# A change to a kernel

A Trainium2 kernel in Tile for eight cores. Each change is traced through the code before it is run; then its result is given, and at the end why.

## The inputs

From the reference program:

~~~python
D_MODEL = 1024
BATCH = 1
SEQ = 512
DEPTH = 2
GRID_W = 64
CTX_LEN = 256
E_CONV = 768
CONV_WIDTH = 31
E_FOURIER = 512
FOURIER_GROUPS = 4
E_REC = 768
REC_HEADS = 6
REC_KEY = E_REC // REC_HEADS
REC_VAL = E_REC // REC_HEADS
CHUNK = 32
N_BRANCH = 3
EPS = 1e-6
K_MAX = 1.0 - 1e-6
_SPLIT_SIZES = (E_CONV, E_CONV, E_CONV,
                E_FOURIER, E_FOURIER,
                E_REC, E_REC, E_REC, E_REC, E_REC,
                N_BRANCH * D_MODEL)
D_IN = 3 * E_CONV + 2 * E_FOURIER + 5 * E_REC + N_BRANCH * D_MODEL
kernel_name = "hybrid_conv_fourier_hgrn2_dit_block"
_drawn_inputs = setup_float32
def setup_float32(seed: int = 0) -> dict:
    key = jax.random.key(0)
    ks = jax.random.split(key, 24)
    def nrm(k, shape, scale):
        return jax.random.normal(k, shape, jnp.float32) * scale
    return {
        "x": nrm(ks[0], (BATCH, SEQ, D_MODEL), 1.0),
        "c": nrm(ks[1], (BATCH, D_MODEL), 1.0),
        "ctx": nrm(ks[2], (BATCH, CTX_LEN, D_MODEL), 1.0),
        "c_ctx": nrm(ks[3], (D_MODEL,), 1.0),
        "w_ada": nrm(ks[4], (DEPTH, D_MODEL, 3 * D_MODEL), 0.5 * D_MODEL ** -0.5),
        "b_ada": nrm(ks[5], (DEPTH, 3 * D_MODEL), 0.02),
        "norm_g": 1.0 + nrm(ks[6], (DEPTH, D_MODEL), 0.02),
        "w_in": nrm(ks[7], (DEPTH, D_MODEL, D_IN), D_MODEL ** -0.5),
        "conv_w": nrm(ks[8], (DEPTH, CONV_WIDTH, 1, E_CONV), CONV_WIDTH ** -0.5),
        "conv_b": nrm(ks[9], (DEPTH, E_CONV), 0.02),
        "conv_ln_g": 1.0 + nrm(ks[10], (DEPTH, E_CONV), 0.02),
        "conv_ln_b": nrm(ks[11], (DEPTH, E_CONV), 0.02),
        "rec_lb": nrm(ks[12], (2, DEPTH, E_REC), 0.5),
        "rec_norm_g": 1.0 + nrm(ks[13], (DEPTH, E_REC), 0.02),
        "w_pa": nrm(ks[14], (DEPTH, E_CONV, D_MODEL), E_CONV ** -0.5),
        "w_pb": nrm(ks[15], (DEPTH, E_FOURIER, D_MODEL), E_FOURIER ** -0.5),
        "w_pc": nrm(ks[16], (DEPTH, E_REC, D_MODEL), E_REC ** -0.5),
        "w_out": nrm(ks[17], (DEPTH, D_MODEL, D_MODEL), D_MODEL ** -0.5),
        "final_g": 1.0 + nrm(ks[18], (D_MODEL,), 0.02),
    }
def setup_float32(seed=0):
    import zlib
    import numpy as np
    out = dict(_drawn_inputs(seed))
    spreads = {}
    factors = {'ctx': 8.0,
     'c_ctx': 8.0,
     'b_ada': 3.797,
     'norm_g': 7.487,
     'conv_b': 8.0,
     'conv_ln_g': 21.452,
     'conv_ln_b': 23.277,
     'rec_lb': 2.737,
     'rec_norm_g': 8.0,
     'final_g': 8.497}
    for name, (base, spread) in spreads.items():
        noise = np.random.default_rng([zlib.crc32(name.encode()), seed]).standard_normal(out[name].shape)
        drawn = base * np.exp(spread * noise) if base else spread * noise
        out[name] = __import__('jax').numpy.asarray(drawn.astype(out[name].dtype))
    for name, factor in factors.items():
        out[name] = (out[name] * factor).astype(out[name].dtype)
    return out
def setup_inputs():
    return {k: jnp.asarray(v).astype(jnp.bfloat16) for k, v in setup_float32(0).items()}
~~~

## The kernel

This version passes the check below. Parts that the changes do not touch are left out, as marked.

~~~python
import math
import ml_dtypes
import numpy as np
import concourse.bass as bass
from concourse import mybir
FP = mybir.dt.float32
BF = mybir.dt.bfloat16
U16 = mybir.dt.uint16
AF = mybir.ActivationFunctionType
OP = mybir.AluOpType
GROUPS = [list(range(8))]
EPS = 1e-6
LN_FMIN = float(math.log(1.0 - float(np.float32(1.0 - 1e-6))))
NEG_LN_KMAX = float(-math.log(float(np.float32(1.0 - 1e-6))))
A_VAL, A_GATE, A_Z, B_U, B_Z, Q_, FF, FB, I_, C_Z, GATES = (
    0, 768, 1536, 2304, 2816, 3328, 4096, 4864, 5632, 6400, 7168)
def input_shard_spec():
    all8 = ("core_a", "core_b", "hbm")
    return {
        "w_ada": (None, None, all8),
        "b_ada": (None, all8),
        "conv_w": (None, None, None, all8),
        "conv_b": (None, all8),
    }
def _tables():
    bf = ml_dtypes.bfloat16
    quarter = 256
# ... lines 28 to 32 left out
    emb = np.concatenate([
        np.broadcast_to(emb_r[:, None, :], (8, 64, 512)),
        np.broadcast_to(emb_c[None], (8, 64, 512))], -1).reshape(512, 1024).astype(np.float32)
    def dft(n):
        k = np.arange(n)
        ang = 2.0 * np.pi * ((k[:, None] * k[None, :]) % n) / n
        return np.cos(ang) / np.sqrt(n), np.sin(ang) / np.sqrt(n)
# ... lines 40 to 48 left out
    same = (s // 32) == (t // 32)
# ... lines 50 to 53 left out
    mm = np.stack([cf & ~rf, cf & rf, cb & ~rb, cb & rb]).astype(np.uint16)
# ... lines 55 to 57 left out
def kernel(tc, ins, outs):
    nc = tc.nc
    V, S, G, T = nc.vector, nc.scalar, nc.gpsimd, nc.tensor
# ... lines 61 to 66 left out
    with ExitStack() as es:
        cp = es.enter_context(tc.sbuf_pool(name="cp", bufs=1))
        wp = es.enter_context(tc.sbuf_pool(name="wp", bufs=1))
        s0p = tc.sbuf_pool(name="s0p", bufs=1)
        su = s0p.__enter__()
        ps = es.enter_context(tc.psum_pool(name="ps", bufs=1))
        def P_mm(dt=FP):
            return ps.tile([128, 1024 if dt == FP else 2048], dt, tag="mm", bufs=2, name="mm")
        def P_rc(dt=FP):
            return ps.tile([128, 1024 if dt == FP else 2048], dt, tag="rc", bufs=2, name="rc")
        def gather(dst, src, nm, pat, ns=5000):
            with tc.collective(replica_groups=GROUPS, shared_outs=[dst], sems=1, stream=nm) as cc:
                (recv,) = cc.sems
                inc = cc.remote_dma_broadcast_einops(dst, src, remote_sem=recv, repeat=pat)
                cc.wait_inc(recv, inc, acquire=[dst], expected_ns=ns)
        xo = su.tile([96, 1024], BF, tag="xo", name="xo")
        nc.sync.dma_start(out=xo[0:64, :], in_=ins["x"][0][bass.ds(pid * 64, 64), :])
        nc.sync.dma_start(out=xo[64:96, :], in_=ins["ctx"][0][bass.ds(pid * 32, 32), :])
        ident = cp.tile([128, 128], BF, name="ident")
        nc.scalar.dma_start(out=ident[:], in_=tab["ident"][:, :])
        cin = su.tile([16, 128], BF, name="cin")
        nc.scalar.dma_start(out=cin[0:8, :], in_=ins["c"][0, :].rearrange("(a p) -> a p", p=128))
        nc.scalar.dma_start(out=cin[8:16, :], in_=ins["c_ctx"][:].rearrange("(a p) -> a p", p=128))
        wada = [su.tile([128, 8, 384], BF, name="wada0", tag="wada0"),
                wp.tile([128, 8, 384], BF, name="wada1", tag="w_pc")]
        embo = su.tile([128, 8, 64], FP, tag="embo", name="embo")
        nc.sync.dma_start(out=embo[:], in_=tab["embT"][bass.ds(pid, 1), :, :].rearrange("o p (k t) -> (o p) k t", t=64))
        nc.sync.dma_start(out=wada[0][:], in_=ins["w_ada"][0].rearrange("(k p) n -> p k n", p=128))
        prmA = su.tile([32, 128], BF, name="prmA")
# ... lines 96 to 98 left out
        ones_m = cp.tile([128, 128], BF, name="ones_m")
        V.memset(ones_m[:], 1.0 / 1024.0)
        eps_t = cp.tile([128, 1], FP, name="eps_t")
# ... lines 102 to 104 left out
        cT = su.tile([128, 16], FP, name="cT")
        V.tensor_copy(cT[:], c_p[:, 0:16])
        cth = su.tile([128, 16], FP, name="cth")
        last_tanh = S.activation(cth[:], cT[:], AF.Tanh, scale=0.5)
        cs2 = su.tile([128, 16], FP, name="cs2")
        V.scalar_tensor_tensor(cs2[:], cth[:], 1.0, cT[:], OP.add, OP.mult)
        csl = cp.tile([128, 8, 2], BF, name="csl")
# ... lines 112 to 114 left out
        prA = cp.tile([128, 32], FP, name="prA")
        V.tensor_copy(prA[:], prA_p[:, 0:32])
        modT = [cp.tile([128, 8, 6], FP, name=f"modT{l}") for l in range(2)]
        def do_mod(l):
            mp = P_rc()
            for o in range(3):
                for k in range(8):
                    T.matmul(mp[:, 2 * o:2 * o + 2], lhsT=wada[l][:, k, 128 * o:128 * o + 128], rhs=csl[:, k, :],
                             start=(k == 0), stop=(k == 7), skip_group_check=True)
            ms_ = cp.tile([128, 6], FP, name=f"modsh{l}")
            V.tensor_tensor(ms_[:].rearrange("p (o v) -> p o v", v=2), mp[:, 0:6].rearrange("p (o v) -> p o v", v=2),
                            prA[:, 3 * l:3 * l + 3].unsqueeze(2).to_broadcast([128, 3, 2]), OP.add)
            gather(modT[l][:], ms_[:], f"mod{l}", "R p f -> S p R f")
        def mod_vecs(l):
            mv = modT[l][:].rearrange("p r (o v) -> p (r o) v", v=2)
            g = cp.tile([128, 8, 2], FP, name=f"g{l}")
            V.scalar_tensor_tensor(g[:], mv[:, 8:16, :], 1.0,
                                   prA[:, 6 + 8 * l:14 + 8 * l].unsqueeze(2).to_broadcast([128, 8, 2]), OP.add, OP.mult)
            return g, mv[:, 0:8, :], mv[:, 16:24, :]
# ... lines 134 to 137 left out
        xT = cp.tile([128, 8, 96], FP, name="xT")
        S.copy(xT[:, :, 64:96], xpv[:, :, 64:96])
        V.tensor_tensor(xT[:, :, 0:64], xpv[:, :, 0:64], embo[:], OP.add)
        hT = [cp.tile([128, 8, 2, 96], BF, name=f"hT{i}") for i in range(4)]
        msx_last = [None]
        def mean_square(sqs):
            mp = P_rc()
            for i, (t, n) in enumerate(sqs):
                for j in range(n):
                    m_ = T.matmul(mp[:, 0:96], lhsT=ones_m[:], rhs=t[:, j, :], start=(i == 0 and j == 0),
                             stop=(i == len(sqs) - 1 and j == n - 1))
            msx_last[0] = getattr(m_, "ins", m_)
            return mp
        sq0 = su.tile([128, 8, 96], BF, tag="sq0", name="sq0")
# ... lines 152 to 155 left out
        rs0 = su.tile([128, 96], FP, name="rs0")
# ... lines 157 to 160 left out
        xn0 = [su.tile([128, 2, 96], BF, name=f"xn0{i}") for i in range(4)]
# ... lines 162 to 165 left out
        MT = [("ff", [(FF + head * 128, 128)]), ("fb", [(FB + head * 128, 128)]), ("q", [(Q_ + head * 128, 128)]),
# ... lines 167 to 171 left out
        def load_win(l, res, sel_, after=None):
            d_ = None
            for nm, parts in MT[sel_]:
                t = wp.tile([128, 8, 128], BF, tag="wi", bufs=6, name=f"wi_{nm}{l}")
                if after is not None:
                    V.tensor_copy(t[0:1, 0, 0:1], after)
                    after = None
                o = 0
                for off, wd in parts:
                    d_ = nc.sync.dma_start(out=t[:, :, o:o + wd],
                                           in_=w_in[l][:, bass.ds(off, wd)].rearrange("(k p) n -> p k n", p=128))
                    o += wd
                res[nm] = t[:, :, 0:o]
            return d_
        win = {}
        load_win(0, win, slice(0, 2))
        prm = su.tile([128, 128], BF, name="prm")
        V.memset(prm[:], 0.0)
        nc.sync.dma_start(out=prm[0:62, 0:96], in_=ins["conv_w"][:, :, 0, :].rearrange("l w c -> (l w) c"))
        nc.sync.dma_start(out=prm[62:64, 0:96], in_=ins["conv_b"][:, :])
        for l in range(2):
            for g in range(3):
                nc.sync.dma_start(out=prm[31 * l + 8 * g:31 * l + 8 * g + 7, 96:128], in_=ins["conv_w"][l, 24:31, 0, 32 * g:32 * g + 32])
        nc.sync.dma_start(out=prm[64:80, 0:96], in_=ins["conv_ln_g"][:, :].rearrange("l (k p) -> (l k) p", p=96))
        nc.sync.dma_start(out=prm[80:96, 0:96], in_=ins["conv_ln_b"][:, :].rearrange("l (k p) -> (l k) p", p=96))
        nc.sync.dma_start(out=prm[96:100, :], in_=ins["rec_lb"].rearrange("d l c -> (d l) c")[:, bass.ds(head * 128, 128)])
        nc.sync.dma_start(out=prm[100:102, :], in_=ins["rec_norm_g"][:, bass.ds(head * 128, 128)])
        es.enter_context(tc.manual_schedule(engines={mybir.EngineType.SP}))
        dq = load_win(0, win, slice(2, 3), hT[0][0:1, 0, 0, 0:1])
        te = cp.tile([128, 128], BF, name="te")
        mask = cp.tile([128, 4, 128], U16, name="mask")
        identf = cp.tile([128, 128], FP, name="identf")
# ... lines 204 to 217 left out
        dg = cp.tile([128, 24, 96], BF, name="dg")
        G.memset(dg[96:128].bitcast(FP), 0.0)
        def make_dg(E, l):
            E.tensor_tensor(dg[0:96, :, :], ident[0:96, 0:96].unsqueeze(1).to_broadcast([96, 24, 96]),
                            prmT[0:96, 31 * l:31 * l + 24].unsqueeze(2).to_broadcast([96, 24, 96]), OP.mult)
            for g in range(3):
                E.tensor_tensor(dg[96:128, 8 * g:8 * g + 8, 32 * g:32 * g + 32],
                                ident[96:128, 96:128].unsqueeze(1).to_broadcast([32, 8, 32]),
                                prmT[96:128, 31 * l + 8 * g:31 * l + 8 * g + 8].unsqueeze(2).to_broadcast([32, 8, 32]), OP.mult)
        with tc.issue_after(getattr(aff_v, "ins", aff_v)), tc.issue_after(getattr(aff_s, "ins", aff_s)):
            prmT_p = P_rc(BF)
            T.transpose(prmT_p[:, 0:128], prm[:], ident[:])
            prmT = cp.tile([128, 128], FP, name="prmT")
            V.tensor_scalar(prmT[:, 0:62], prmT_p[:, 0:62], 0.5, None, OP.mult)
            V.tensor_copy(prmT[:, 62:128], prmT_p[:, 62:128])
            dlt = cp.tile([128, 2], FP, name="dlt")
            lbv = prmT[:, 96:100].rearrange("p (d l) -> p d l", l=2)
            V.tensor_tensor(dlt[:], lbv[:, :, 1], lbv[:, :, 0], OP.subtract)
            V.tensor_scalar(dlt[:], dlt[:], 40.0, -80.0, OP.min, OP.max)
            ed = cp.tile([128, 2], FP, name="ed")
            S.activation(ed[:], dlt[:], AF.Exp)
            nl1 = cp.tile([128, 2], FP, name="nl1")
            S.activation(nl1[:], ed[:], AF.Ln, bias=1.0)
            lb1 = cp.tile([128, 2], FP, name="lb1")
            V.tensor_tensor(lb1[:], dlt[:], nl1[:], OP.subtract)
            S.activation(lb1[:], lb1[:], AF.Exp)
        make_dg(G, 0)
        def load_mix(l, after=None):
            pa = wp.tile([96, 8, 1024], BF, tag="w_pa", name=f"w_pa{l}")
            pb = wp.tile([128, 8, 1024], BF, tag="w_pb", name=f"w_pb{l}")
            pc = wp.tile([128, 6, 1024], BF, tag="w_pc", name=f"w_pc{l}")
            if after is not None:
                for t in (pa, pb, pc):
                    V.tensor_copy(t[0:1, 0, 0:1], after)
            nc.sync.dma_start(out=pb[0:64], in_=ins["w_pb"][l].rearrange("(k p) n -> p k n", p=64))
            nc.sync.dma_start(out=pa[:], in_=ins["w_pa"][l].rearrange("(k p) n -> p k n", p=96))
            nc.sync.dma_start(out=pc[:], in_=ins["w_pc"][l].rearrange("(k p) n -> p k n", p=128))
            return pa, pb, pc
        ones_ln = cp.tile([96, 96], BF, name="ones_ln")
        V.memset(ones_ln[:], 1.0)
        ones_r = cp.tile([128, 128], BF, name="ones_r")
        V.memset(ones_r[:], 1.0 / 128.0)
        rmask = cp.tile([128, 768], BF, name="rmask")
        V.memset(rmask[:], 1.0)
        V.memset(rmask[:].rearrange("p (n c) -> p n c", c=128)[:, :, 0:1], 0.0)
        ux = cp.tile([128, 3, 542], BF, name="ux")
        uc = cp.tile([128, 3, 286], BF, name="uc")
        G.memset(ux[:].bitcast(FP), 0.0)
        G.memset(uc[:].bitcast(FP), 0.0)
        KB = [cp.tile([128, 4, 24, 32], BF, name=f"KB{d}") for d in range(2)]
        KR = [cp.tile([128, 24, 32], BF, name=f"KR{d}") for d in range(2)]
        K64 = [cp.tile([128, 6, 128], BF, name=f"K64{d}") for d in range(2)]
        K32 = [cp.tile([128, 6, 256], BF, name=f"K32{d}") for d in range(2)]
        Asb = [cp.tile([128, 6, 128], BF, name=f"Asb{d}") for d in range(2)]
# ... lines 272 to 278 left out
        last_nat = [None]
        def proj_nat(w, wd, l, psum, ctx=True):
            for k in range(8):
                h_ = hT[k // 2][:, :, k % 2, :]
                m_ = T.matmul(psum[0:wd, 0:512], lhsT=w[:, k, :], rhs=h_[:, :, 0:64], start=(k == 0), stop=(k == 7))
                if ctx:
                    m_ = T.matmul(psum[0:wd, 512:768], lhsT=w[:, k, :], rhs=h_[:, :, 64:96], start=(k == 0), stop=(k == 7))
            last_nat[0] = getattr(m_, "ins", m_)
        last_pe = [None]
        def proj_own(w, wd, l, psum):
            for k in range(8):
                h_ = hT[k // 2][:, :, k % 2, :]
                if l == 0:
                    for hh in range(2):
                        mm_ = T.matmul(psum[0:wd, 512 * hh:512 * hh + 384], lhsT=w[:, k], rhs=h_[:, 4 * hh:4 * hh + 4, :],
                                 start=(k == 0), stop=(k == 7))
                else:
                    mm_ = T.matmul(psum[0:wd, 0:512], lhsT=w[:, k], rhs=h_[:, :, 0:64], start=(k == 0), stop=(k == 7))
            last_pe[0] = getattr(mm_, "ins", mm_)
        def own_view(psum, wd, l):
            if l == 0:
                return psum[0:wd, :].rearrange("p (h c) -> p h c", h=2)[:, :, 0:384].rearrange("p h (r t) -> p h r t", t=96)
            return psum[0:wd, 0:512].rearrange("p (h r t) -> p h r t", h=2, t=64)
        def load_tab(l, after=None):
            t5 = sp.tile([128, 2, 4, 512], BF, tag="t5", name=f"t5{l}")
            t2 = sp.tile([128, 2, 2, 256], BF, tag="t2", name="t2") if l == 0 else None
            if after is not None:
                V.tensor_copy(t5[0:1, 0, 0, 0:1], after)
            for k in range(2):
                nc.sync.dma_start(out=t5[:, k], in_=tab["t5"][k].rearrange("(a p) t -> p a t", p=128))
            if l == 0:
                for k in range(2):
                    nc.sync.dma_start(out=t2[:, k], in_=tab["t2"][k].rearrange("(a p) t -> p a t", p=128))
            return t5, t2
        def layer(l, win, mixw, tabs, hook=None):
            t5, t2 = tabs
            nt = 96 if l == 0 else 64
            nch = 6 if l == 0 else 4
            NT = 768 if l == 0 else 512
            bufA = sp.tile([128, 8, 2, 96], BF, tag="bufA", name=f"bufA{l}")
            bufB = sp.tile([64, 8, 96], BF, tag="bufB", name=f"bufB{l}")
            bufG = sp.tile([128, 8, 3, 96], BF, tag="bufG", name=f"bufG{l}")
            rA = sp.tile([128, 8, 2, 96], BF, tag="rA", name=f"rA{l}")
            rB = sp.tile([64, 8, 96], BF, tag="rB", name=f"rB{l}")
            rG = sp.tile([128, 8, 3, 96], BF, tag="rG", name=f"rG{l}")
            rC = sp.tile([128, 8, 96], BF, tag="rC", name=f"rC{l}")
            def a2a(dst, src, nm):
                with tc.collective(replica_groups=GROUPS, shared_outs=[dst], sems=1, stream=nm) as cc:
                    (recv,) = cc.sems
                    pat = "R p S f -> S p R f" if len(src.shape) == 3 else "R p S a f -> S p R a f"
                    inc = cc.remote_dma_broadcast_einops(dst, src, remote_sem=recv, rearrange=pat)
                    cc.wait_inc(recv, inc, acquire=[dst], expected_ns=4500)
            zc, E, ab, cc_, Bd, decd = {}, {}, {}, {}, {}, {}
            for d, nm in enumerate(("ff", "fb")):
                zp = P_mm()
                proj_nat(win[nm], 128, l, zp)
                z = sp.tile([128, 768], FP, tag=f"z{d}", name="z")
                e = sp.tile([128, 768], FP, tag=f"e{d}", name="e")
# ... lines 337 to 343 left out
            q = sp.tile([128, 768], BF, tag="q", name="q")
# ... lines 345 to 348 left out
            v = sp.tile([128, 6, 128], BF, tag="v", name="v")
            vp = P_mm()
            proj_nat(win["v"], 128, l, vp)
            vT = sp.tile([128, 768], BF, tag="keT", name="vT")
            with tc.high_priority():
                S.copy(vT[:], vp[:, 0:768])
            vq = P_rc(BF)
            for n in range(6):
                T.transpose(vq[:, 128 * n:128 * n + 128], vT[:, 128 * n:128 * n + 128], ident[:])
            V.tensor_copy(v[:].rearrange("p n c -> p (n c)"), vq[:, 0:768])
            for d in range(2):
                fwd = d == 0
                Lg, u = E[d], zc[d]
                l1 = sp.tile([128, 24, 32], FP, tag="tmp", name="tmp", bufs=3)[:].rearrange("p a b -> p (a b)")
                ln_ = S.activation(l1, E[d][:], AF.Ln, bias=1.0)
                (V if d == 0 else G).tensor_tensor(u[:], zc[d][:], l1, OP.add)
                if l == 0:
                    V.tensor_scalar(Lg[:], l1, -1.0, LN_FMIN, OP.mult, OP.max)
                else:
                    ln_ = S.activation(E[d][:], E[d][:], AF.Ln, scale=lb1[:, d:d + 1], bias=1.0)
                    V.tensor_tensor(Lg[:], E[d][:], l1, OP.subtract)
                    V.tensor_scalar(Lg[:], Lg[:], LN_FMIN, None, OP.max)
# ... lines 371 to 373 left out
                b = sp.tile([128, 768], FP, tag=f"b{d}", name="b")
                V.tensor_tensor_scan(b[:], rmask[:], Lg[:], 0.0, OP.mult, OP.add)
                B = sp.tile([128, 6], FP, tag=f"B{d}", name="B")
# ... lines 377 to 382 left out
                dec = sp.tile([128, 6], FP, tag=f"dec{d}", name="dec")
# ... lines 384 to 387 left out
            sb = sp.tile([96, 8, 96], BF, tag="sqya", bufs=1, name="sb")[0:64].rearrange("p r t -> p (r t)")
            with tc.high_priority():
                tg = sp.tile([128, 768], FP, tag="f", bufs=3, name="tg")
# ... lines 391 to 394 left out
            with tc.high_priority():
                bu = sp.tile([128, 768], BF, tag="czs", name="bu")
# ... lines 397 to 412 left out
            for d in range(2):
# ... lines 414 to 418 left out
                ke = sp.tile([128, 6, 128], BF, tag="eq", name="ke", bufs=2)
                if fwd:
                    tmp = sp.tile([128, 24, 32], FP, tag="tmp", name="tmp", bufs=3)
# ... lines 422 to 429 left out
                keT = sp.tile([128, 6, 128], BF, tag="keT", name="keT")
# ... lines 431 to 439 left out
                stb = sp.tile([128, 6, 128], BF, tag=f"stb{d}", name="stb")
                prev = None
                before = {}
                for n in order[:-1]:
                    stt[n] = sp.tile([128, 128], FP, tag=f"st{d}", name="st", bufs=2)
# ... lines 445 to 452 left out
                qi = sp.tile([128, 6, 128], BF, tag=f"qi{d}", name="qi")
                eq = sp.tile([128, 768], BF, tag="eq", name="eq", bufs=2)
# ... lines 455 to 457 left out
                else:
                    tmp = sp.tile([128, 24, 32], FP, tag="tmp", name="tmp", bufs=3)
# ... lines 460 to 466 left out
                tmp = sp.tile([128, 24, 32], FP, tag="tmp", name="tmp", bufs=3)
# ... lines 468 to 472 left out
                q64 = sp.tile([128, 6, 64], BF, tag="q64", name="q64")
                eq = sp.tile([128, 768], BF, tag="eq", name="eq", bufs=2)
# ... lines 475 to 483 left out
                tmp = sp.tile([128, 24, 32], FP, tag="tmp", name="tmp", bufs=3)
# ... lines 485 to 491 left out
                q32 = sp.tile([128, 12, 32], BF, tag="q32", name="q32")
                eq = sp.tile([128, 768], BF, tag="eq", name="eq", bufs=2)
# ... lines 494 to 499 left out
                tmp = sp.tile([128, 24, 32], FP, tag="tmp", name="tmp", bufs=3)
                tv = tmp[:].rearrange("p a b -> p (a b)").rearrange("p (m c) -> p m c", c=8)
                G.tensor_tensor(tv[:, 0:n96], a96[:, 0:n96], a96[:, 0:n96, rb:rb + 1].to_broadcast([128, n96, 8]), OP.subtract)
                eq = sp.tile([128, 768], BF, tag="eq", name="eq", bufs=2)
                S.activation(eq[:, 0:NT], tmp[:].rearrange("p a b -> p (a b)")[:, 0:NT], AF.Exp)
                qb = sp.tile([128, 768], BF, tag="qb", name="qb")
# ... lines 506 to 508 left out
                for i in range(4):
# ... lines 510 to 512 left out
                    tmp = sp.tile([128, 24, 32], FP, tag="tmp", name="tmp", bufs=3)
# ... lines 514 to 558 left out
            with tc.high_priority():
                ucs = sp.tile([128, 6, 128], BF, tag="m", bufs=2, name="ucs")
# ... lines 561 to 578 left out
            with tc.high_priority():
                th = sp.tile([128, 768], FP, tag="f", bufs=3, name="th")
# ... lines 581 to 602 left out
            poA = sp.tile([128, 4, 1024], BF, tag="t5", name=f"w_poA{l}")
            wo = ins["w_out"][l].rearrange("(k p) n -> p k n", p=128)
            nc.sync.dma_start(out=poA[:], in_=wo[:, 0:4, :])
            a2a(rB[:, :, 0:nt], bufB[:, :, 0:nt], "B")
            czs = sp.tile([128, 768], BF, tag="czs", name="czs")
            czp = P_mm()
            proj_nat(win["cz"], 128, l, czp, ctx=(l == 0))
            with tc.high_priority():
                cth_ = sp.tile([128, 768], FP, tag="f", bufs=3, name="cth_")
                S.activation(cth_[:, 0:NT], czp[:, 0:NT], AF.Tanh, scale=0.5)
                V.scalar_tensor_tensor(czs[:, 0:NT], cth_[:, 0:NT], 1.0, czp[:, 0:NT], OP.add, OP.mult)
            op_ = P_rc()
            for n in range(nch):
                o = op_[:, 128 * n:128 * n + 128]
                todo = []
                for d in range(2):
                    todo.append((v[:, n, :], Asb[d][:, n, :]))
                    stb, qi, before = un[d]
                    if before[n] is not None:
                        todo.append((stb[:, before[n], :], qi[:, n, :]))
                for i, (a_, b_) in enumerate(todo):
                    T.matmul(o, lhsT=a_, rhs=b_, start=(i == 0), stop=(i == len(todo) - 1), skip_group_check=True)
            osq = sp.tile([128, 768], BF, tag="eq", bufs=2, name="osq")
            sqa = S.activation(osq[:, 0:NT], op_[:, 0:NT], AF.Square)
            with tc.issue_after(getattr(sqa, "ins", sqa)):
                S.preload_act_table_set("natural_log_exp_and_others")
            oz = sp.tile([128, 768], FP, tag="z0", name="oz")
            V.tensor_tensor(oz[:, 0:NT], op_[:, 0:NT], czs[:, 0:NT], OP.mult)
            mp = P_rc()
            T.matmul(mp[:, 0:512], lhsT=ones_r[:], rhs=osq[:, 0:512], start=True, stop=True)
            if l == 0:
                T.matmul(mp[:, 512:768], lhsT=ones_r[:], rhs=osq[:, 512:768], start=True, stop=True)
            rs = sp.tile([128, 768], FP, tag="e0", name="rs")
            S.activation(rs[:, 0:NT], mp[:, 0:NT], AF.Ln, bias=eps_t[:])
            S.activation(rs[:, 0:NT], rs[:, 0:NT], AF.Exp, scale=-0.5)
            def gate_tile(j):
                p = P_mm()
                proj_own(win[f"g{j}"], 128, l, p)
                with tc.high_priority():
                    S.copy(bufG[:, :, j, 0:nt].rearrange("p (h r) t -> p h r t", h=2), own_view(p, 128, l))
            gate_tile(0)
            mu = P_rc()
            with tc.issue_after(last_pe[0]):
                for r in range(8):
                    mm_ = T.matmul(mu[0:96, 0:nt], lhsT=ones_ln[:], rhs=rA[0:96, r, 0, 0:nt], start=(r == 0), stop=(r == 7))
            mus = sp.tile([96, 96], FP, tag="mus", name="mus")
            V.tensor_scalar(mus[:, 0:nt], mu[0:96, 0:nt], 1.0 / 768.0, None, OP.mult)
            xc = sp.tile([128, 768], FP, tag="f", bufs=3, name="xc")[0:96].rearrange("p (r t) -> p r t", t=96)
            xcs = V.tensor_tensor(xc[:, :, 0:nt], rA[0:96, :, 0, 0:nt], mus[:, 0:nt].unsqueeze(1).to_broadcast([96, 8, nt]), OP.subtract)
            sq = sp.tile([96, 8, 96], BF, tag="sqya", bufs=1, name="sq")
            with tc.issue_after(getattr(xcs, "ins", xcs)):
                rg = prmT[:, 100 + l:101 + l]
                bufC = sp.tile([128, 8, 96], BF, tag="qi1", name=f"bufC{l}")
                V.scalar_tensor_tensor(bufC[:, :, 0:64], oz[:, 0:512].rearrange("p (r t) -> p r t", t=64), rg,
                                       rs[:, 0:512].rearrange("p (r t) -> p r t", t=64), OP.mult, OP.mult)
                if l == 0:
                    V.scalar_tensor_tensor(bufC[:, :, 64:96], oz[:, 512:768].rearrange("p (r t) -> p r t", t=32), rg,
                                           rs[:, 512:768].rearrange("p (r t) -> p r t", t=32), OP.mult, OP.mult)
                a2a(rC[:, :, 0:nt], bufC[:, :, 0:nt], "C")
            S.activation(sq[:, :, 0:nt], xc[:, :, 0:nt], AF.Square)
            with tc.issue_after(getattr(mm_, "ins", mm_)):
                gate_tile(1)
            var = P_rc()
            with tc.issue_after(last_pe[0]):
                for r in range(8):
                    mv_ = T.matmul(var[0:96, 0:nt], lhsT=ones_ln[:], rhs=sq[:, r, 0:nt], start=(r == 0), stop=(r == 7))
            rst = sp.tile([96, 96], FP, tag="rst", name="rst")
            S.activation(rst[:, 0:nt], var[0:96, 0:nt], AF.Ln, scale=1.0 / 768.0, bias=eps_t[0:96])
            S.activation(rst[:, 0:nt], rst[:, 0:nt], AF.Exp, scale=-0.5)
            V.tensor_tensor(xc[:, :, 0:nt], xc[:, :, 0:nt], rst[:, 0:nt].unsqueeze(1).to_broadcast([96, 8, nt]), OP.mult)
            for r in range(8):
                V.tensor_scalar(xc[:, r, 0:nt], xc[:, r, 0:nt], prmT[0:96, 64 + 8 * l + r:65 + 8 * l + r],
                                prmT[0:96, 80 + 8 * l + r:81 + 8 * l + r], OP.mult, OP.add)
            tl = sp.tile([128, 768], FP, tag="f", bufs=3, name="tl")[0:96].rearrange("p (r t) -> p r t", t=96)
            ln_tanh = S.activation(tl[:, :, 0:nt], xc[:, :, 0:nt], AF.Tanh, scale=0.5)
            V.tensor_tensor(xc[:, :, 0:nt], xc[:, :, 0:nt], rA[0:96, :, 1, 0:nt], OP.mult)
            ya = sp.tile([96, 8, 96], BF, tag="sqya", bufs=1, name="ya")
            V.scalar_tensor_tensor(ya[:, :, 0:nt], tl[:, :, 0:nt], 1.0, xc[:, :, 0:nt], OP.add, OP.mult)
            with tc.issue_after(getattr(mv_, "ins", mv_)):
                gate_tile(2)
            if hook is not None:
                hook()
            a2a(rG[:, :, :, 0:nt], bufG[:, :, :, 0:nt], "Gt")
            def gview(br):
                return rG[:, :, :, 0:nt].rearrange("p r j t -> p (r j) t")[:, 8 * br:8 * br + 8, :]
            gth = {}
            for br in (1, 2, 0):
                gth[br] = sp.tile([128, 8, 96], BF, tag=("czs", "stb0", "stb1")[br], name="gth")
                gt_ = S.activation(gth[br][:, :, 0:nt], gview(br), AF.Tanh, scale=0.5)
            def branch(kt, lhs, rhs, br):
                m = sp.tile([128, 8, 96], BF, tag="m", bufs=2, name="m")
                for hh in range(2):
                    yp = (P_mm if hh == 0 else P_rc)()
                    yv = yp[:, 0:4 * nt].rearrange("p (j t) -> p j t", t=nt)
                    for j in range(4):
                        for r in range(kt):
                            T.matmul(yv[:, j, :], lhsT=lhs(r, 4 * hh + j), rhs=rhs(r), start=(r == 0), stop=(r == kt - 1), skip_group_check=True)
                    V.scalar_tensor_tensor(m[:, 4 * hh:4 * hh + 4, 0:nt], gth[br][:, 4 * hh:4 * hh + 4, 0:nt], 1.0, yv, OP.add, OP.mult)
                return m
            js = lambda w: (lambda r, j: w[:, r, 128 * j:128 * j + 128])
            mb_ = branch(8, js(pb[0:64]), lambda r: rB[:, r, 0:nt], 1)
            poB = wp.tile([128, 4, 1024], BF, tag="w_pb", name=f"w_poB{l}")
            nc.sync.dma_start(out=poB[:], in_=wo[:, 4:8, :])
            def po(k):
                return (poA if k < 4 else poB)[:, k % 4, :]
            mc_ = branch(6, js(pc), lambda r: rC[:, r, 0:nt], 2)
            V.tensor_tensor(mb_[:, :, 0:nt], mc_[:, :, 0:nt], mb_[:, :, 0:nt], OP.add)
            ma_ = branch(8, js(pa), lambda r: ya[:, r, 0:nt], 0)
            yT = sp.tile([128, 8, 96], BF, tag="keT", name="yT")
            for hh in range(2):
                hs = slice(4 * hh, 4 * hh + 4)
                V.scalar_tensor_tensor(yT[:, hs, 0:nt], ma_[:, hs, 0:nt], 0.5, mb_[:, hs, 0:nt], OP.mult, OP.add)
            with tc.issue_after(getattr(ln_tanh, "ins", ln_tanh)), tc.issue_after(getattr(gt_, "ins", gt_)):
                S.preload_act_table_set("natural_log_exp_and_others")
            ow = [P_mm(), P_mm(), P_rc()]
            if l == 0:
                t1 = sp.tile([128, 768], FP, tag="e1", name="t1")[:].rearrange("p (j t) -> p j t", t=96)
                xg = sp.tile([128, 768], FP, tag="z0", name="xg")[:].rearrange("p (j t) -> p j t", t=96)
                sqx = sp.tile([128, 768], BF, tag="q", name="sqx")[:].rearrange("p (j t) -> p j t", t=96)
# ... lines 722 to 737 left out
                rsx = sp.tile([128, 96], FP, tag="mus", name="rsx")
                S.activation(rsx[:], msx[:, 0:96], AF.Ln, bias=eps_t[:])
                ex_ = S.activation(rsx[:], rsx[:], AF.Exp, scale=-0.5)
                hwn = sp.tile([128, 8, 96], BF, tag="qi0", name="hown")
                for pi in range(4):
                    hs = slice(2 * pi, 2 * pi + 2)
                    V.tensor_tensor(xg[:, hs, :], xg[:, hs, :], rsx[:].unsqueeze(1).to_broadcast([128, 2, 96]), OP.mult)
                    for vv, sl, n_ in streams:
                        hw_ = V.tensor_tensor(hwn[:, hs, sl], xg[:, hs, sl], s1[:, hs, vv:vv + 1].to_broadcast([128, 2, n_]), OP.add)
                    gather(hT[pi][:], hwn[:, hs, :], f"H{pi}", "R p k t -> S p R k t")
                with tc.issue_after(msx_last[0]), tc.issue_after(getattr(ex_, "ins", ex_)), tc.issue_after(getattr(hw_, "ins", hw_)):
                    xr_p = P_mm()
                    for k in range(8):
                        T.transpose(xr_p[0:64, 128 * k:128 * k + 128], xT[:, k, 0:64], identf[:])
                    xrow = [sp.tile([64, 512], FP, tag=("t2", "xrow")[i], name="xrow") for i in range(2)]
                    for i in range(2):
                        S.copy(xrow[i][:], xr_p[0:64, 512 * i:512 * i + 512])
                    gcol = sp.tile([128, 8, 64], BF, tag="qb", name="gcol")
                    V.tensor_scalar(gcol[:], gate1[:, :, 0:1].to_broadcast([128, 8, 64]), 0.25, None, OP.mult)
                    gr_p = P_mm()
                    for k in range(8):
                        T.matmul(gr_p[0:64, 128 * k:128 * k + 128], lhsT=gcol[:, k, :], rhs=ident[:], start=True, stop=True, skip_group_check=True)
                    gt1 = sp.tile([64, 1024], BF, tag="gt1", name="gt1")
                    S.copy(gt1[:], gr_p[0:64, :])
                nxt["xrow"], nxt["gt1"] = xrow, gt1
            else:
                xrow, gt1 = nxt["xrow"], nxt["gt1"]
                fg = wp.tile([64, 1024], BF, tag="wi", bufs=6, name="fg")
                nc.sync.dma_start(out=fg[:], in_=ins["final_g"][:].partition_broadcast(64))
                ssx = sp.tile([64, 5], FP, tag="ssx", name="ssx")
                xfg = [sp.tile([128, 768], FP, tag="f", bufs=3, name="xfg")[0:64, 0:512] for _ in range(2)]
                for pi, (c0, c1) in enumerate(((0, 512), (512, 768), (768, 1024))):
                    n_, hh = c1 - c0, c0 // 512
                    xr_ = xrow[hh][:, c0 % 512:c0 % 512 + n_]
                    for j in range(8):
                        T.matmul(ow[pi][0:64, 0:n_], lhsT=yT[:, j, 0:64], rhs=po(j)[:, c0:c1], start=(j == 0), stop=(j == 7))
                    tx = sp.tile([128, 24, 32], FP, tag="tmp", bufs=3, name="tx")[:].rearrange("p a b -> p (a b)")[0:64, 0:n_]
# ... lines 775 to 782 left out
                for hh in range(2):
                    cs_ = slice(512 * hh, 512 * hh + 512)
                    xf = sp.tile([64, 512], BF, tag="eq", bufs=2, name="xf")
                    V.tensor_scalar(xf[:], xfg[hh], ssx[:, 4:5], None, OP.mult)
                    allx = wp.tile([64, 8, 512], BF, tag=("w_pa", "w_pc")[hh], name="allx")
                    gather(allx[:], xf[:], f"O{hh}", "R p f -> S p R f")
                    nc.sync.dma_start(out=outs[0][0].rearrange("(r p) d -> p r d", p=64)[:, :, cs_], in_=allx[:])
        def k32v(K, n, h):
            return K[:, n, 0:128] if h == 0 else K[:, n, 128:256]
        s0p.__exit__(None, None, None)
        sp = es.enter_context(tc.sbuf_pool(name="sp", bufs=1, reuse_waits="tile"))
        tab0 = load_tab(0)
        load_win(0, win, slice(6, 12))
        nxt = {"win": {}}
        def mid0():
            do_mod(1)
            nxt["mod"] = mod_vecs(1)
            return load_mix(0)
        def end0():
            load_win(1, nxt["win"], slice(0, 6))
        layer(0, win, mid0, tab0, end0)
# ... lines 804 to 809 left out
~~~

## The check

Each version is built for the chip and then run in the instruction-level simulator with its race detector on. The run must end, and the outputs must be finite and agree with the reference within bounds. A version can fail by a data race, a semaphore race, a deadlock, NaN or inf, wrong values, a read of memory that it has not written, or a refusal by the build. The simulator fills memory that was never written with NaN and refuses most reads of bytes that still belong to an earlier tile. Tile gives a tile its slot at its first write; tiles of one tag take their slots in the order in which the code first writes them, while other ready work may be reordered; a deadlock over slots is found when the kernel is built.

## Change 1, to the kernel above

~~~diff
--- before.py
+++ after.py
@@ -185,7 +185,7 @@
             return d_
         win = {}
         load_win(0, win, slice(0, 2))
-        prm = su.tile([128, 128], BF, name="prm")
+        prm = wp.tile([128, 128], BF, tag="w_pa", name="prm")
         V.memset(prm[:], 0.0)
         nc.sync.dma_start(out=prm[0:62, 0:96], in_=ins["conv_w"][:, :, 0, :].rearrange("l w c -> (l w) c"))
         nc.sync.dma_start(out=prm[62:64, 0:96], in_=ins["conv_b"][:, :])
@@ -224,24 +224,6 @@
                 E.tensor_tensor(dg[96:128, 8 * g:8 * g + 8, 32 * g:32 * g + 32],
                                 ident[96:128, 96:128].unsqueeze(1).to_broadcast([32, 8, 32]),
                                 prmT[96:128, 31 * l + 8 * g:31 * l + 8 * g + 8].unsqueeze(2).to_broadcast([32, 8, 32]), OP.mult)
-        with tc.issue_after(getattr(aff_v, "ins", aff_v)), tc.issue_after(getattr(aff_s, "ins", aff_s)):
-            prmT_p = P_rc(BF)
-            T.transpose(prmT_p[:, 0:128], prm[:], ident[:])
-            prmT = cp.tile([128, 128], FP, name="prmT")
-            V.tensor_scalar(prmT[:, 0:62], prmT_p[:, 0:62], 0.5, None, OP.mult)
-            V.tensor_copy(prmT[:, 62:128], prmT_p[:, 62:128])
-            dlt = cp.tile([128, 2], FP, name="dlt")
-            lbv = prmT[:, 96:100].rearrange("p (d l) -> p d l", l=2)
-            V.tensor_tensor(dlt[:], lbv[:, :, 1], lbv[:, :, 0], OP.subtract)
-            V.tensor_scalar(dlt[:], dlt[:], 40.0, -80.0, OP.min, OP.max)
-            ed = cp.tile([128, 2], FP, name="ed")
-            S.activation(ed[:], dlt[:], AF.Exp)
-            nl1 = cp.tile([128, 2], FP, name="nl1")
-            S.activation(nl1[:], ed[:], AF.Ln, bias=1.0)
-            lb1 = cp.tile([128, 2], FP, name="lb1")
-            V.tensor_tensor(lb1[:], dlt[:], nl1[:], OP.subtract)
-            S.activation(lb1[:], lb1[:], AF.Exp)
-        make_dg(G, 0)
         def load_mix(l, after=None):
             pa = wp.tile([96, 8, 1024], BF, tag="w_pa", name=f"w_pa{l}")
             pb = wp.tile([128, 8, 1024], BF, tag="w_pb", name=f"w_pb{l}")
@@ -260,6 +242,24 @@
         rmask = cp.tile([128, 768], BF, name="rmask")
         V.memset(rmask[:], 1.0)
         V.memset(rmask[:].rearrange("p (n c) -> p n c", c=128)[:, :, 0:1], 0.0)
+        prmT = cp.tile([128, 128], FP, name="prmT")
+        dlt = cp.tile([128, 2], FP, name="dlt")
+        ed = cp.tile([128, 2], FP, name="ed")
+        nl1 = cp.tile([128, 2], FP, name="nl1")
+        lb1 = cp.tile([128, 2], FP, name="lb1")
+        def params():
+            prmT_p = P_rc(BF)
+            T.transpose(prmT_p[:, 0:128], prm[:], ident[:])
+            V.tensor_scalar(prmT[:, 0:62], prmT_p[:, 0:62], 0.5, None, OP.mult)
+            V.tensor_copy(prmT[:, 62:128], prmT_p[:, 62:128])
+            lbv = prmT[:, 96:100].rearrange("p (d l) -> p d l", l=2)
+            V.tensor_tensor(dlt[:], lbv[:, :, 1], lbv[:, :, 0], OP.subtract)
+            V.tensor_scalar(dlt[:], dlt[:], 40.0, -80.0, OP.min, OP.max)
+            S.activation(ed[:], dlt[:], AF.Exp)
+            S.activation(nl1[:], ed[:], AF.Ln, bias=1.0)
+            V.tensor_tensor(lb1[:], dlt[:], nl1[:], OP.subtract)
+            S.activation(lb1[:], lb1[:], AF.Exp)
+            make_dg(G, 0)
         ux = cp.tile([128, 3, 542], BF, name="ux")
         uc = cp.tile([128, 3, 286], BF, name="uc")
         G.memset(ux[:].bitcast(FP), 0.0)
@@ -312,6 +312,8 @@
             return t5, t2
         def layer(l, win, mixw, tabs, hook=None):
             t5, t2 = tabs
+            if l == 1:
+                gate1 = nxt["mod"][2]
             nt = 96 if l == 0 else 64
             nch = 6 if l == 0 else 4
             NT = 768 if l == 0 else 512
@@ -356,6 +358,16 @@
             for n in range(6):
                 T.transpose(vq[:, 128 * n:128 * n + 128], vT[:, 128 * n:128 * n + 128], ident[:])
             V.tensor_copy(v[:].rearrange("p n c -> p (n c)"), vq[:, 0:768])
+            if l == 0:
+                params()
+            else:
+                gcol = sp.tile([128, 8, 64], BF, tag="qb", name="gcol")
+                G.tensor_scalar(gcol[:], gate1[:, :, 0:1].to_broadcast([128, 8, 64]), 0.25, None, OP.mult)
+                gr_p = P_rc()
+                for k in range(8):
+                    T.matmul(gr_p[0:64, 128 * k:128 * k + 128], lhsT=gcol[:, k, :], rhs=ident[:], start=True, stop=True, skip_group_check=True)
+                gt1 = sp.tile([64, 1024], BF, tag="gt1", name="gt1")
+                S.copy(gt1[:], gr_p[0:64, :])
             for d in range(2):
                 fwd = d == 0
                 Lg, u = E[d], zc[d]
@@ -609,32 +621,49 @@
             proj_nat(win["cz"], 128, l, czp, ctx=(l == 0))
             with tc.high_priority():
                 cth_ = sp.tile([128, 768], FP, tag="f", bufs=3, name="cth_")
-                S.activation(cth_[:, 0:NT], czp[:, 0:NT], AF.Tanh, scale=0.5)
+                cz_tanh = S.activation(cth_[:, 0:NT], czp[:, 0:NT], AF.Tanh, scale=0.5)
                 V.scalar_tensor_tensor(czs[:, 0:NT], cth_[:, 0:NT], 1.0, czp[:, 0:NT], OP.add, OP.mult)
-            op_ = P_rc()
-            for n in range(nch):
-                o = op_[:, 128 * n:128 * n + 128]
-                todo = []
-                for d in range(2):
-                    todo.append((v[:, n, :], Asb[d][:, n, :]))
-                    stb, qi, before = un[d]
-                    if before[n] is not None:
-                        todo.append((stb[:, before[n], :], qi[:, n, :]))
-                for i, (a_, b_) in enumerate(todo):
-                    T.matmul(o, lhsT=a_, rhs=b_, start=(i == 0), stop=(i == len(todo) - 1), skip_group_check=True)
-            osq = sp.tile([128, 768], BF, tag="eq", bufs=2, name="osq")
-            sqa = S.activation(osq[:, 0:NT], op_[:, 0:NT], AF.Square)
-            with tc.issue_after(getattr(sqa, "ins", sqa)):
-                S.preload_act_table_set("natural_log_exp_and_others")
-            oz = sp.tile([128, 768], FP, tag="z0", name="oz")
-            V.tensor_tensor(oz[:, 0:NT], op_[:, 0:NT], czs[:, 0:NT], OP.mult)
-            mp = P_rc()
-            T.matmul(mp[:, 0:512], lhsT=ones_r[:], rhs=osq[:, 0:512], start=True, stop=True)
-            if l == 0:
-                T.matmul(mp[:, 512:768], lhsT=ones_r[:], rhs=osq[:, 512:768], start=True, stop=True)
-            rs = sp.tile([128, 768], FP, tag="e0", name="rs")
-            S.activation(rs[:, 0:NT], mp[:, 0:NT], AF.Ln, bias=eps_t[:])
-            S.activation(rs[:, 0:NT], rs[:, 0:NT], AF.Exp, scale=-0.5)
+            preload = S.preload_act_table_set
+            with tc.issue_after(getattr(cz_tanh, "ins", cz_tanh)):
+                preload("natural_log_exp_and_others")
+            onm = {}
+            def out_norm():
+                op_ = P_rc()
+                for n in range(nch):
+                    o = op_[:, 128 * n:128 * n + 128]
+                    todo = []
+                    for d in range(2):
+                        todo.append((v[:, n, :], Asb[d][:, n, :]))
+                        stb, qi, before = un[d]
+                        if before[n] is not None:
+                            todo.append((stb[:, before[n], :], qi[:, n, :]))
+                    for i, (a_, b_) in enumerate(todo):
+                        T.matmul(o, lhsT=a_, rhs=b_, start=(i == 0), stop=(i == len(todo) - 1), skip_group_check=True)
+                osq = sp.tile([128, 768], BF, tag="eq", bufs=2, name="osq")
+                S.activation(osq[:, 0:NT], op_[:, 0:NT], AF.Square)
+                oz = sp.tile([128, 768], FP, tag="z0", name="oz")
+                V.tensor_tensor(oz[:, 0:NT], op_[:, 0:NT], czs[:, 0:NT], OP.mult)
+                mp = P_rc()
+                mp_ = T.matmul(mp[:, 0:512], lhsT=ones_r[:], rhs=osq[:, 0:512], start=True, stop=True)
+                if l == 0:
+                    mp_ = T.matmul(mp[:, 512:768], lhsT=ones_r[:], rhs=osq[:, 512:768], start=True, stop=True)
+                rs = sp.tile([128, 768], FP, tag="e0", name="rs")
+                S.activation(rs[:, 0:NT], mp[:, 0:NT], AF.Ln, bias=eps_t[:])
+                S.activation(rs[:, 0:NT], rs[:, 0:NT], AF.Exp, scale=-0.5)
+                onm.update(oz=oz, rs=rs, last=getattr(mp_, "ins", mp_))
+            def send_c():
+                oz, rs = onm["oz"], onm["rs"]
+                rg = prmT[:, 100 + l:101 + l]
+                bufC = sp.tile([128, 8, 96], BF, tag="qi1", name=f"bufC{l}")
+                V.scalar_tensor_tensor(bufC[:, :, 0:64], oz[:, 0:512].rearrange("p (r t) -> p r t", t=64), rg,
+                                       rs[:, 0:512].rearrange("p (r t) -> p r t", t=64), OP.mult, OP.mult)
+                if l == 0:
+                    V.scalar_tensor_tensor(bufC[:, :, 64:96], oz[:, 512:768].rearrange("p (r t) -> p r t", t=32), rg,
+                                           rs[:, 512:768].rearrange("p (r t) -> p r t", t=32), OP.mult, OP.mult)
+                a2a(rC[:, :, 0:nt], bufC[:, :, 0:nt], "C")
+                return bufC
+            if l == 0:
+                out_norm()
             def gate_tile(j):
                 p = P_mm()
                 proj_own(win[f"g{j}"], 128, l, p)
@@ -650,15 +679,9 @@
             xc = sp.tile([128, 768], FP, tag="f", bufs=3, name="xc")[0:96].rearrange("p (r t) -> p r t", t=96)
             xcs = V.tensor_tensor(xc[:, :, 0:nt], rA[0:96, :, 0, 0:nt], mus[:, 0:nt].unsqueeze(1).to_broadcast([96, 8, nt]), OP.subtract)
             sq = sp.tile([96, 8, 96], BF, tag="sqya", bufs=1, name="sq")
-            with tc.issue_after(getattr(xcs, "ins", xcs)):
-                rg = prmT[:, 100 + l:101 + l]
-                bufC = sp.tile([128, 8, 96], BF, tag="qi1", name=f"bufC{l}")
-                V.scalar_tensor_tensor(bufC[:, :, 0:64], oz[:, 0:512].rearrange("p (r t) -> p r t", t=64), rg,
-                                       rs[:, 0:512].rearrange("p (r t) -> p r t", t=64), OP.mult, OP.mult)
-                if l == 0:
-                    V.scalar_tensor_tensor(bufC[:, :, 64:96], oz[:, 512:768].rearrange("p (r t) -> p r t", t=32), rg,
-                                           rs[:, 512:768].rearrange("p (r t) -> p r t", t=32), OP.mult, OP.mult)
-                a2a(rC[:, :, 0:nt], bufC[:, :, 0:nt], "C")
+            if l == 0:
+                with tc.issue_after(getattr(xcs, "ins", xcs)):
+                    bufC = send_c()
             S.activation(sq[:, :, 0:nt], xc[:, :, 0:nt], AF.Square)
             with tc.issue_after(getattr(mm_, "ins", mm_)):
                 gate_tile(1)
@@ -680,13 +703,17 @@
             V.scalar_tensor_tensor(ya[:, :, 0:nt], tl[:, :, 0:nt], 1.0, xc[:, :, 0:nt], OP.add, OP.mult)
             with tc.issue_after(getattr(mv_, "ins", mv_)):
                 gate_tile(2)
+            if l == 1:
+                with tc.issue_after(last_pe[0]):
+                    out_norm()
+                bufC = send_c()
             if hook is not None:
                 hook()
             a2a(rG[:, :, :, 0:nt], bufG[:, :, :, 0:nt], "Gt")
             def gview(br):
                 return rG[:, :, :, 0:nt].rearrange("p r j t -> p (r j) t")[:, 8 * br:8 * br + 8, :]
             gth = {}
-            for br in (1, 2, 0):
+            for br in ((1, 2, 0) if l == 0 else (1, 0, 2)):
                 gth[br] = sp.tile([128, 8, 96], BF, tag=("czs", "stb0", "stb1")[br], name="gth")
                 gt_ = S.activation(gth[br][:, :, 0:nt], gview(br), AF.Tanh, scale=0.5)
             def branch(kt, lhs, rhs, br):
@@ -705,13 +732,18 @@
             nc.sync.dma_start(out=poB[:], in_=wo[:, 4:8, :])
             def po(k):
                 return (poA if k < 4 else poB)[:, k % 4, :]
-            mc_ = branch(6, js(pc), lambda r: rC[:, r, 0:nt], 2)
-            V.tensor_tensor(mb_[:, :, 0:nt], mc_[:, :, 0:nt], mb_[:, :, 0:nt], OP.add)
-            ma_ = branch(8, js(pa), lambda r: ya[:, r, 0:nt], 0)
             yT = sp.tile([128, 8, 96], BF, tag="keT", name="yT")
+            if l == 0:
+                mc_ = branch(6, js(pc), lambda r: rC[:, r, 0:nt], 2)
+                V.tensor_tensor(mb_[:, :, 0:nt], mc_[:, :, 0:nt], mb_[:, :, 0:nt], OP.add)
+                ma_ = branch(8, js(pa), lambda r: ya[:, r, 0:nt], 0)
+            else:
+                ma_ = branch(8, js(pa), lambda r: ya[:, r, 0:nt], 0)
+                V.scalar_tensor_tensor(mb_[:, :, 0:nt], ma_[:, :, 0:nt], 0.5, mb_[:, :, 0:nt], OP.mult, OP.add)
+                ma_ = branch(6, js(pc), lambda r: rC[:, r, 0:nt], 2)
             for hh in range(2):
                 hs = slice(4 * hh, 4 * hh + 4)
-                V.scalar_tensor_tensor(yT[:, hs, 0:nt], ma_[:, hs, 0:nt], 0.5, mb_[:, hs, 0:nt], OP.mult, OP.add)
+                V.scalar_tensor_tensor(yT[:, hs, 0:nt], ma_[:, hs, 0:nt], 0.5 if l == 0 else 1.0, mb_[:, hs, 0:nt], OP.mult, OP.add)
             with tc.issue_after(getattr(ln_tanh, "ins", ln_tanh)), tc.issue_after(getattr(gt_, "ins", gt_)):
                 S.preload_act_table_set("natural_log_exp_and_others")
             ow = [P_mm(), P_mm(), P_rc()]
@@ -744,7 +776,7 @@
                     V.tensor_tensor(xg[:, hs, :], xg[:, hs, :], rsx[:].unsqueeze(1).to_broadcast([128, 2, 96]), OP.mult)
                     for vv, sl, n_ in streams:
                         hw_ = V.tensor_tensor(hwn[:, hs, sl], xg[:, hs, sl], s1[:, hs, vv:vv + 1].to_broadcast([128, 2, n_]), OP.add)
-                    gather(hT[pi][:], hwn[:, hs, :], f"H{pi}", "R p k t -> S p R k t")
+                    gather(hT[pi][:], hwn[:, hs, :], f"K{pi}", "R p k t -> S p R k t")
                 with tc.issue_after(msx_last[0]), tc.issue_after(getattr(ex_, "ins", ex_)), tc.issue_after(getattr(hw_, "ins", hw_)):
                     xr_p = P_mm()
                     for k in range(8):
@@ -752,16 +784,9 @@
                     xrow = [sp.tile([64, 512], FP, tag=("t2", "xrow")[i], name="xrow") for i in range(2)]
                     for i in range(2):
                         S.copy(xrow[i][:], xr_p[0:64, 512 * i:512 * i + 512])
-                    gcol = sp.tile([128, 8, 64], BF, tag="qb", name="gcol")
-                    V.tensor_scalar(gcol[:], gate1[:, :, 0:1].to_broadcast([128, 8, 64]), 0.25, None, OP.mult)
-                    gr_p = P_mm()
-                    for k in range(8):
-                        T.matmul(gr_p[0:64, 128 * k:128 * k + 128], lhsT=gcol[:, k, :], rhs=ident[:], start=True, stop=True, skip_group_check=True)
-                    gt1 = sp.tile([64, 1024], BF, tag="gt1", name="gt1")
-                    S.copy(gt1[:], gr_p[0:64, :])
-                nxt["xrow"], nxt["gt1"] = xrow, gt1
+                nxt["xrow"] = xrow
             else:
-                xrow, gt1 = nxt["xrow"], nxt["gt1"]
+                xrow = nxt["xrow"]
                 fg = wp.tile([64, 1024], BF, tag="wi", bufs=6, name="fg")
                 nc.sync.dma_start(out=fg[:], in_=ins["final_g"][:].partition_broadcast(64))
                 ssx = sp.tile([64, 5], FP, tag="ssx", name="ssx")
~~~

### Trace

1. Hunks, in order.
 - `prm`: moves from pool `su` to `wp`, tag `w_pa`.
 - The block after `make_dg` (transpose of `prm`, `prmT`, `dlt`, `ed`, `nl1`, `lb1`, `make_dg(G, 0)`) is removed. It returns as `params()`, with its five `cp` tiles allocated beside it; the `issue_after(aff_v/aff_s)` edges go.
 - `layer`: `gate1 = nxt["mod"][2]` for l == 1.
 - After the `v` copy: `params()` for l == 0; for l == 1 `gcol` (tag `qb`, now GpSimd), `gr_p` (now `rc`) and `gt1`.
 - `cz_tanh` gains a name and a preload behind it; the preload behind Square goes.
 - `out_norm()` and `send_c()` wrap old code. Layer 0 calls them where they stood, layer 1 after `gate_tile(2)`.
 - The `gth` order, the branch order and the final scale change in layer 1.
 - Stream `H{pi}` becomes `K{pi}`.
 - `gcol`/`gr_p`/`gt1` are removed from the end of layer 0, and `nxt["gt1"]` goes.

2. `prm`. Size: [128,128] BF is 256 bytes per partition; `pa` is 8·1024·2 = 16384 in the same tag, so the slot does not grow. First write: `V.memset(prm[:], 0.0)`, then the printed DMAs fill rows on top, ordered by Tile. Does another `w_pa` tile claim the slot before the transpose reads `prm`? The printed users are `pa` in `load_mix` and `allx` at the end; `wada[1]` sits in `w_pc`. `load_mix(0)` runs through `mid0`, passed as `mixw`; its call inside `layer` is in a left-out line. If it comes after `params()`, `pa`'s DMA waits for the transpose. If it came earlier, the DMA would still wait for `prm`'s last reader.

3. Could that SP wait close a cycle? SP is in `manual_schedule`, so a blocked DMA holds later SP work. `T.transpose(prmT_p[:, 0:128], prm[:], ident[:])` needs the `prm` DMAs, issued before `manual_schedule` is entered, `ident`, and an `rc` slot. On PE it stands near the projections of ff, fb, q and v. `load_win(0, win, slice(6, 12))` waits on the six `wi` slots, which those same projections and those of agb and bu free; they need nothing queued on SP behind the mix loads, as far as printed. No cycle appears. Moving `prm` out of `su` is also necessary: `s0p.__exit__` runs before `layer`, and a late read from `su` would have met `sp` tiles. `wp` lives in `es`, so the read is sound.

4. Who reads `prmT`, `dg` or `lb1` before `params()` writes them? `lb1` is read in the l == 1 arm only. `prmT` is printed in `make_dg`, in `rg` and in the LayerNorm scale, all later. `dg`'s users are left out; code before `params()` inside `layer` covers only the z/e work (337–343) and q (345–348), and outside it lines 272–278. The conv needs `ux`, whose data come later. The zero fill of `dg[96:128]` remains above. `make_dg(G, 0)` reads SBUF only, legal for GpSimd; `dlt` and `lb1` keep their order. The dropped `issue_after` edges carried ordering for speed; data edges come from the tiles. `aff_v` and `aff_s` merely become unused here.

5. PSUM. `mm` and `rc` are each 2 × 4 KiB, 16 KiB in all, unchanged. In layer 0 the `rc` order is `vq`, `prmT_p`, next; `prmT_p` is freed by two V reads. In layer 1 `gr_p` takes the place after `vq`: eight matmuls of 128 fp32 columns, four per bank, rows 0:64, each `start=True, stop=True`. Does `start` of the second harm the first? The Trainium skill's PSUM page states that the first-matmul flag clears bits, not data, and nothing here accumulates twice. `S.copy` then frees it.

6. `gcol` on GpSimd. The input `gate1` is `mv[:, 16:24, :]`, a view of `modT[1]` in SBUF, and the output is SBUF: no PSUM operand. `nxt["mod"] = mod_vecs(1)` was set in `mid0` during layer 0, and index 2 of `(g, mv[0:8], mv[16:24])` is the gate. The shape [128,8,1] broadcasts to [128,8,64], as before. Tag `qb`: layer 0's last `qb`, then `gcol`, then layer 1's `qb` at d = 0. `gcol` is freed by the eight matmuls, which precede d = 0's work. `gt1` is now a local of the l == 1 call, written before the else branch uses it, and `nxt["gt1"]` is no longer read in printed code.

7. `out_norm` late in layer 1. It reads `v`, `Asb`, `stb`, `qi` and `czs`. Which tags are retaken between the old and new places? `f` (`xc`, `tl`), `sqya`, `mus`, `rst`, and `rc` by `mu` and `var`; none of those holds its inputs. `bufC` takes `qi1` in `send_c`, after the `op_` matmuls read `qi`. `gth` takes `stb0`, `czs`, `stb1`, written after `out_norm` in program order, so each waits for the matmuls or for `oz`. `osq` takes `eq`, `oz` `z0`, `rs` `e0`; layer 1's next `eq` is `xf`, later.
 PE order: `issue_after(last_pe[0])` points to `gate_tile(2)`, already traced, which needs `hT`, `win`, an `mm` slot and, by its own `issue_after`, the `var` matmuls issued before it. `op_` and `mp` take `rc` after `mu` and `var`, freed by `mus` and the `rst` Ln. No backward edge.

8. Act tables. `cz_tanh` is bound before its use. The Trainium skill says a load is placed before any activation needing another set, so a mistimed preload costs only time.

9. Combination in layer 1. `m` has two buffers: `mb_` in one, `ma_` (branch 0) in the other, then `mb_ = 0.5·ma_ + mb_` frees the first `ma_`. Does the third `m` tile need `mb_`'s slot, while `yT` still reads `mb_`? Tile allocates from the free pool, and the freed one is `ma_`'s. Then `yT = 1.0·mc + mb_`. Old: 0.5·a + (c + b); new: c + (0.5·a + b): the same sum with a different bf16 rounding. Layer 0 keeps 0.5. `gth[2]` is computed third and used third; `gt_` is still the last tanh.

10. Collectives. Every core traces the same order: C, then the hook, then Gt. Renaming H to K puts these four gathers on streams of their own. Is overwriting `hT` on a peer still held back? The collective names `shared_outs=[dst]`, and collectives carry ready signals that peers wait for, so the write waits for the local readers of `hT`. The recv semaphore and the expected count stay per collective. How stream names map to semaphores is not printed; four more single-semaphore streams are small against the 256 on the core, of which some are reserved.

11. Weighing. No fault follows from the printed lines. The riskiest new access is the late `prm` read from slot `w_pa`, closed by the slot wait of `pa` on the transpose and by the early `prm` DMAs. Next is the delayed `out_norm`, whose inputs are retaken only by tiles first written after it. The residue is the left-out `mixw()` call and `dg` readers, and the K streams. The forecast is a pass.

Verdict before the run: it passes the check (chance of passing: 77 in 100).

### Result

The version passed the check.

## Why change 1 passed

A near version deadlocked:

~~~text
concourse.bass_interp.DeadlockException: Deadlock detected!
Tile mm_414 (needed by I-415, InstMatmult from kernel.py::283) is waiting for a slot of tag 'mm' (without tag= or offset=, a tile's tag is its name) of pool 'ps' (bufs=2); all of that tag's slots are held by mm_371, mm_392.
If the tiles on a line above must be live at the same time, raise bufs= for their tag or give some of them another tag.
Core 0, ins I-341, BassTilePoolBoundary (release boundary of pool s0p) from kernel.py::817 deadlocked waiting for instruction I-461, InstMatmult from kernel.py::252 to complete in instruction I-341
[cut]
~~~

From that version to this one:

~~~diff
--- before.py
+++ after.py
@@ -186,5 +186,5 @@
         win = {}
         load_win(0, win, slice(0, 2))
-        prm = su.tile([128, 128], BF, name="prm")
+        prm = wp.tile([128, 128], BF, tag="w_pa", name="prm")
         V.memset(prm[:], 0.0)
         nc.sync.dma_start(out=prm[0:62, 0:96], in_=ins["conv_w"][:, :, 0, :].rearrange("l w c -> (l w) c"))
~~~

The risky point is the new late read of `prm`: `T.transpose(prmT_p[:, 0:128], prm[:], ident[:])` now runs in `params()`, called inside `layer(0, ...)`, after `s0p.__exit__(None, None, None)`. The line that keeps it right is `prm = wp.tile([128, 128], BF, tag="w_pa", name="prm")`: `wp` stays open in `es`, so the closing of `s0p` does not wait for that transpose.

The near version differs in this line alone; there `prm` sat in `su`. The message shows I-341, the `BassTilePoolBoundary` that releases `s0p`, waiting for the matmul I-461, and `mm_414` waiting for a slot of tag `mm` held by `mm_371` and `mm_392`. Counted from the hunks of the change, `kernel.py::252` is the transpose of `prm` in `params()` and `kernel.py::283` is a matmul of `proj_nat`, so the release of `s0p` waits for the late transpose. The rest of the cycle is likely this: `sp` takes the released space, so `z` and `e` wait for the release; without them the `mm` tiles of the first projections are not read out; the projection into `mm_414` gets no slot; and the transpose writes an `rc` tile that is first written after `vq`, which needs `vT` and through it a later `mm` tile. The message does not name the holders' readers, and the lines that write `z` and `e` are left out.

In the version before the change `prm` was in `su` too, but the transpose was traced before `s0p` closed, so the release waited only for earlier work.

The deciding rule, that a pool's release waits for the last accesses of its tiles, can be read off the message: the release boundary of `s0p` waits for a matmul that reads a tile of that pool.

On a chip. No chip run of this version is shown, and a pass in the simulator leaves that open.

The trace in hindsight. Step 3 decided it, seeing that `prm` had to leave `su`. Its mechanism is false: "a late read from `su` would have met `sp` tiles". The run shows no overwritten read; the release boundary waited for I-461 and the build deadlocked. Step 7 says "none of those holds its inputs", and the printed lines agree; its list leaves out `mm`, which the gate tiles take and which holds no input either, while the `eq`, `z0` and `e0` writes it treats next moved with `out_norm` itself. Steps 2, 3 and 4 rested on left-out lines (the `mixw()` call, the readers of `dg`), and step 10 on unprinted stream handling; the pass settles these doubts for the simulator. Step 9's slot choice leaned on the allocator, but the last read of the first `ma_` is written before the third `m` tile's first write and does not depend on it, so that tile can wait for the slot without a cycle.

To carry over. When a read is moved past the closing of a tile pool, check which pool owns the tile: the release waits for that read, and tiles of the next pool that the read stands behind can then close a cycle.
